# A change to a kernel

A Trainium2 kernel in Tile for eight cores. Each change is traced through the code before it is run; then its result is given, and at the end why.

## The inputs

From the reference program:

~~~python
D_MODEL = 2048
BATCH = 1
SEQ = 256
DEPTH = 2
N_MIXERS = 2
EPS = 1e-6
DA_HEADS = 8
DA_HEAD_DIM = 128
DA_V_DIM = 2 * DA_HEAD_DIM
DA_QK_WIDTH = DA_HEADS * 2 * DA_HEAD_DIM
DA_V_WIDTH = DA_HEADS * DA_V_DIM
ROPE_THETA = 500000.0
ROPE_DIM = DA_HEAD_DIM // 4
Q_BLOCK = 128
SSM_D_INNER = 2 * D_MODEL
SSM_HEAD_DIM = 64
SSM_HEADS = SSM_D_INNER // SSM_HEAD_DIM
SSM_GROUPS = 8
SSM_HPG = SSM_HEADS // SSM_GROUPS
SSM_D_STATE = 128
SSM_CONV = 4
SSM_CHUNK = 128
SSM_CONV_DIM = SSM_D_INNER + 2 * SSM_GROUPS * SSM_D_STATE
SSM_IN_DIM = SSM_D_INNER + SSM_CONV_DIM + SSM_HEADS
D_FF = 4 * D_MODEL
N_ATTN_LAYERS = (DEPTH + 1) // 2
N_SSM_LAYERS = DEPTH // 2
kernel_name = "hybrid_diffattn_mamba2_sqrelu"
_drawn_inputs = setup_float32
def setup_float32(seed: int = 0) -> dict:
    key = jax.random.key(0)
    ks = jax.random.split(key, 20)
    f32 = jnp.float32
    nrm = lambda k, shape, scale: jax.random.normal(k, shape, f32) * scale
    dt0 = jnp.exp(jax.random.uniform(ks[11], (N_SSM_LAYERS, SSM_HEADS), f32, math.log(1e-3), math.log(1e-1)))
    return {
        "x": nrm(ks[0], (BATCH, SEQ, D_MODEL), 1.0),
        "mixer_norm": 1.0 + nrm(ks[1], (DEPTH, D_MODEL), 0.02),
        "mlp_norm": 1.0 + nrm(ks[2], (DEPTH, D_MODEL), 0.02),
        "attn_w_qkv": nrm(ks[3], (N_ATTN_LAYERS, D_MODEL, 2 * DA_QK_WIDTH + DA_V_WIDTH), D_MODEL ** -0.5),
        "attn_q_norm": 1.0 + nrm(ks[4], (N_ATTN_LAYERS, DA_HEAD_DIM), 0.02),
        "attn_k_norm": 1.0 + nrm(ks[5], (N_ATTN_LAYERS, DA_HEAD_DIM), 0.02),
        "attn_lambda": nrm(ks[6], (N_ATTN_LAYERS, 4, DA_HEAD_DIM), 0.1),
        "attn_subln": 1.0 + nrm(ks[7], (N_ATTN_LAYERS, DA_V_DIM), 0.02),
        "attn_w_o": nrm(ks[8], (N_ATTN_LAYERS, DA_V_WIDTH, D_MODEL), DA_V_WIDTH ** -0.5),
        "ssm_w_in": nrm(ks[9], (N_SSM_LAYERS, D_MODEL, SSM_IN_DIM), D_MODEL ** -0.5),
        "ssm_conv_w": nrm(ks[10], (N_SSM_LAYERS, SSM_CONV, SSM_CONV_DIM), SSM_CONV ** -0.5),
        "ssm_conv_b": nrm(ks[12], (N_SSM_LAYERS, SSM_CONV_DIM), 0.02),
        "ssm_dt_bias": dt0 + jnp.log(-jnp.expm1(-dt0)),
        "ssm_a_log": jnp.log(jax.random.uniform(ks[13], (N_SSM_LAYERS, SSM_HEADS), f32, 1.0, 16.0)),
        "ssm_d": 1.0 + nrm(ks[14], (N_SSM_LAYERS, SSM_HEADS), 0.02),
        "ssm_norm": 1.0 + nrm(ks[15], (N_SSM_LAYERS, SSM_D_INNER), 0.02),
        "ssm_w_out": nrm(ks[16], (N_SSM_LAYERS, SSM_D_INNER, D_MODEL), SSM_D_INNER ** -0.5),
        "mlp_w1": nrm(ks[17], (DEPTH, D_MODEL, D_FF), D_MODEL ** -0.5),
        "mlp_w2": nrm(ks[18], (DEPTH, D_FF, D_MODEL), D_FF ** -0.5),
    }
def setup_float32(seed=0):
    import zlib
    import numpy as np
    out = dict(_drawn_inputs(seed))
    spreads = {}
    factors = {'attn_q_norm': 3.415,
     'attn_k_norm': 3.028,
     'attn_subln': 3.479,
     'ssm_conv_b': 4.205,
     'ssm_d': 8.0,
     'ssm_norm': 5.602}
    for name, (base, spread) in spreads.items():
        noise = np.random.default_rng([zlib.crc32(name.encode()), seed]).standard_normal(out[name].shape)
        drawn = base * np.exp(spread * noise) if base else spread * noise
        out[name] = __import__('jax').numpy.asarray(drawn.astype(out[name].dtype))
    for name, factor in factors.items():
        out[name] = (out[name] * factor).astype(out[name].dtype)
    return out
def setup_inputs():
    return {k: jnp.asarray(v).astype(jnp.bfloat16) for k, v in setup_float32(0).items()}
~~~

## The kernel

This version passes the check below. Parts that the changes do not touch are left out, as marked.

~~~python
import math
import ml_dtypes
import numpy as np
import concourse.bass as bass
from concourse import mybir
ALL = ("core_a", "core_b", "hbm")
BF = mybir.dt.bfloat16
F32 = mybir.dt.float32
ACT = mybir.ActivationFunctionType
ALU = mybir.AluOpType
GROUPS = [list(range(8))]
EPS = 1e-6
NEG = -1.0e30
LAM0 = 0.8 - 0.6 * math.exp(0.0)
# ... lines 15 to 25 left out
def _consts():
    i = np.arange(128)
    ident = np.eye(128)
# ... lines 29 to 33 left out
    ones = np.ones((128, 128))
    cb = np.concatenate([ident, tri, mask_kq, mask_qk, inv_d, ones, sel], axis=1)
# ... lines 36 to 38 left out
    cs = np.concatenate([c, c, -s, s], axis=1).reshape(2, 128, 64).transpose(1, 0, 2).reshape(128, 128)
    return cb.astype(ml_dtypes.bfloat16), np.ascontiguousarray(cs).astype(np.float32)
def kernel(tc, ins, outs):
    nc = tc.nc
    cb_np, cs_np = _consts()
    cb_d = nc.inline_tensor(cb_np, name="kconst_b")
    cs_d = nc.inline_tensor(cs_np, name="kconst_f")
    sync_info = mybir.DependencyInfo(mybir.DependencyClass.Sync, mybir.DependencyReason.DATA)
    with (
        tc.sbuf_pool(name="const", bufs=1) as cp,
        tc.sbuf_pool(name="wts", bufs=1) as wp,
        tc.sbuf_pool(name="act", bufs=2) as ap_,
        tc.psum_pool(name="pfill", bufs=3) as pfill,
        tc.psum_pool(name="pmm", bufs=3) as pmm,
        tc.psum_pool(name="paux", bufs=2) as paux,
        tc.manual_schedule(engines={mybir.EngineType.PE, mybir.EngineType.DVE, mybir.EngineType.Activation}),
# ... lines 55 to 62 stand in the diff
            clock[0] += ns
            while True:
                due = [e for e in pending if e[0] <= clock[0]]
                if not due:
                    return
                e = min(due, key=lambda e: e[0])
                pending.remove(e)
                e[1]()
        def later(ns, fn):
            e = [clock[0] + ns, fn]
            pending.append(e)
            return e
        def force(e):
            if e in pending:
                pending.remove(e)
                e[1]()
        def co(ns, gen):
            def step():
                w = next(gen, None)
                if w is not None:
                    later(w, step)
            later(ns, step)
# ... lines 85 to 89 left out
        def drive(gen):
            for ns in gen:
                tick(ns)
        def take(gen, ns):
            while ns > 0:
                w = next(gen, None)
                if w is None:
                    return
                ns -= w
                tick(w)
        def chain(*gens):
            for g in gens:
                yield from g() if callable(g) else g
# ... lines 103 to 117 stand in the diff
        def wload(out, in_, paced=True):
            d = nc.sync.dma_start(out=out, in_=in_)
            if paced and len(wloads) >= 3:
                tc.add_manual_dep(d.ins, wloads[-3].ins.name, sync_info, reason="pace")
            wloads.append(d)
        def kp(ap):
            return ap.rearrange("(k p) f -> p k f", p=128)
        wqk = wp.tile([128, 16, 512], BF, name="wqk", tag="wz")
        wv = wp.tile([128, 16, 256], BF, name="wv", tag="wv")
        wq_d = kp(ins["attn_w_qkv"][0])
        for kg in range(4):
# ... lines 129 to 167 stand in the diff
            (2, ins["ssm_norm"][0].rearrange("(c p) -> c p", p=128), 4),
            (6, cw[:, bass.ds(gpid * 128 + 4096, 128)], 4),
            (10, cw[:, bass.ds(gpid * 128 + 5120, 128)], 4),
        ):
# ... lines 172 to 183 stand in the diff
        x_own = [ap_.tile([16, 2048], BF, name=f"xown{h}", tag="send") for h in range(2)]
        for h in range(2):
            nc.gpsimd.dma_start(out=x_own[h][:], in_=x_d[bass.ds(gpid * 16 + 128 * h, 16), :])
        xg = wp.tile([128, 16, 256], BF, name="xg", tag="wbc")
        w1 = [None, None]
        w2 = [None, None]
        def load_mlp(l):
            w1[l] = wp.tile([128, 16, 1024], BF, name="w1")
            w2[l] = wp.tile([128, 8, 2048], BF, name="w2")
            d1, d2 = kp(ins["mlp_w1"][l]), kp(ins["mlp_w2"][l])
            for f in range(4):
                for kg in range(4):
                    ks = slice(4 * kg, 4 * kg + 4)
# ... lines 197 to 205 left out
        for _ in range(6):
            nc.tensor.matmul(wps[:], lhsT=warm[:], rhs=warm[:].unsqueeze(1).broadcast_to([128, 4, 128]), start=True, stop=True)
        nc.vector.memset(eps_t[:], EPS)
        xbc = cp.tile([128, 6, 259], BF, name="xbc")
        nc.vector.memset(xbc[:, :, 0:3], 0.0)
        identf = cp.tile([128, 128], F32, name="identf")
        nc.vector.tensor_copy(identf[:], ident)
        vec = cp.tile([128, 128], F32, name="vec")
        vps = aux_tile((128, 32), BF)
        nc.tensor.transpose(vps[:], vrows[:], ident[:32, :32])
        nc.vector.tensor_copy(vec[:, 0:32], vps[:])
        def vcol(key, c=0):
            return vec[:, vidx[key] + c:vidx[key] + c + 1]
        def rsqrt_act(out, in_, scale):
            nc.scalar.activation(out, in_, ACT.Ln, bias=eps_t[:out.shape[0]], scale=scale)
# ... lines 221 to 234 stand in the diff
                c = 4 * g + j
                nc.tensor.transpose(tp[:, j], xt[h][:, 128 * c:128 * c + 128], ident)
        def x_gain(h, g, tp):
            gain = vec[:, vidx[("mix", 0)] + 4 * g:vidx[("mix", 0)] + 4 * g + 4]
            nc.vector.tensor_tensor(xg[:, 4 * g:4 * g + 4, 128 * h:128 * h + 128], tp[:], gain.unsqueeze(2).broadcast_to([128, 4, 128]), ALU.mult)
        for g in range(4):
# ... lines 241 to 248 stand in the diff
            for k in range(16):
                nc.tensor.matmul(ps_qk[h][:], lhsT=xg[:, k, 128 * h:128 * h + 128], rhs=wqk[:, k], start=k == 0, stop=k == 15)
                yield 263
        vtile = fill_tile()
        def v_gen(h):
            ps_v[h] = vtile[:, 256 * h:256 * h + 256]
            for k in range(16):
                nc.tensor.matmul(ps_v[h], lhsT=xg[:, k, 128 * h:128 * h + 128], rhs=wv[:, k], start=k == 0, stop=k == 15)
                yield 131
        for _ in qk_gen(0):
            pass
        for _ in v_gen(0):
            pass
        gqk = cp.tile([128, 2, 128], F32, name="gqk")
# ... lines 263 to 284 stand in the diff
            for c in range(16):
                nc.tensor.transpose(tp[:, c], x_own[h][:, 128 * c:128 * c + 128], ident[:16, :16])
            h_own[h] = ap_.tile([128, 16, 16], F32, name=f"hown{h}", bufs=2)
            nc.vector.tensor_copy(h_own[h][:], tp[:])
        kT = cp.tile([128, 2, 256], F32, name="kT")
        vt = cp.tile([128, 2, 256], BF, name="vt")
        def attn_pre(h, mid=None):
            ssq = ap_.tile([128, 4], F32, name="ssq")
            sj = ap_.tile([128, 2, 128], F32, name="sj", tag="xw", bufs=1)
            for c in range(4):
                blk = ps_qk[h][:, 128 * c:128 * c + 128]
                nc.scalar.activation(sj[:, c % 2], blk, ACT.Square, accum_out=ssq[:, c:c + 1])
            r4 = ap_.tile([128, 4], F32, name="r4")
            nc.scalar.activation(r4[:], ssq[:], ACT.Ln, bias=eps_t[:], scale=rx2[h][:])
# ... lines 299 to 304 stand in the diff
            nsin = csf[:, h, 32:48].unsqueeze(1).broadcast_to([128, 4, 16])
            psin = csf[:, h, 48:64].unsqueeze(1).broadcast_to([128, 4, 16])
            nc.vector.tensor_tensor(t2[:, :, 0:16], qn[:, :, 16:32], nsin, ALU.mult)
# ... lines 308 to 315 stand in the diff
            return qn, r4
        def attn_v(h):
            nc.scalar.activation(vt[:, h], ps_v[h], ACT.Copy, scale=rx[h][:])
        def nop():
            pass
        def attn_core(h, qr, r4, hooks, res):
# ... lines 322 to 333 stand in the diff
            for c in range(2):
                nc.tensor.matmul(scv[:, c, 0:128 * nk], lhsT=qT[:, c], rhs=kT[:, c, 0:128 * nk], start=True, stop=False, skip_group_check=True)
                nc.tensor.matmul(scv[:, c, 128 * h:128 * h + 128], lhsT=ident, rhs=mask_qk, start=False, stop=True, skip_group_check=True)
            nmax = ap_.tile([128, 2], F32, name="nmax")
            nc.vector.reduce_max(nmax[:], scv[:, :, 0:128 * nk], axis=mybir.AxisListType.X, negate=True)
            nc.vector.tensor_tensor(nmax[:], nmax[:], r4[:, 0:2], ALU.mult)
            pe = ap_.tile([128, 2, 256], F32, name="pexp", tag="b2", bufs=4)
            psm = ap_.tile([128, 2], F32, name="psm")
            for c in range(2):
                nc.scalar.activation(pe[:, c, 0:128 * nk], scv[:, c, 0:128 * nk], ACT.Exp, bias=nmax[:, c:c + 1], scale=r4[:, c:c + 1], accum_out=psm[:, c:c + 1])
# ... lines 344 to 347 left out
            nc.vector.tensor_scalar(rho[:], psm[:, 0:1], rs[:, 1:2], nlam[:], ALU.mult, ALU.mult)
            am = ap_.tile([128, 256], BF, name="am", bufs=1)
            nc.vector.scalar_tensor_tensor(am[:, 0:128 * nk], pe[:, 1, 0:128 * nk], rho[:], pe[:, 0, 0:128 * nk], ALU.mult, ALU.add)
            r02 = ap_.tile([128, 1], F32, name="r02")
            nc.vector.tensor_scalar(r02[:], rs[:, 0:1], rs[:, 0:1], 1.0 / 256, ALU.mult, ALU.mult)
            hook("pre_aT")
            tp2 = aux_tile((128, 2, 128), BF)
            for j in range(nk):
                nc.tensor.transpose(tp2[:, j], am[:, 128 * j:128 * j + 128], ident)
# ... lines 357 to 371 stand in the diff
                for v in range(2):
                    nc.tensor.matmul(sp[:], lhsT=osq[:, v], rhs=ones[:, 0:1], start=v == 0, stop=v == 1)
                rr = ap_.tile([128, 1], F32, name="rr")
                nc.scalar.activation(rr[:], sp[:], ACT.Ln, bias=eps_t[:], scale=r02[:])
                nc.scalar.activation(rr[:], rr[:], ACT.Exp, scale=-0.5)
                nc.vector.tensor_scalar_mul(rr[:], rr[:], rs[:, 0:1])
                return rr[:]
            yield from tok_out(res, [oT[:, k] for k in range(2)], lambda k: wo[:, k], rr_fn)
        def tok_out(res, lts, wv_, scale_fn=None):
            send = ap_.tile([128, 2048], BF, name="send")
            n = len(lts)
            scale = None
            for j in range(4):
                ps = mm_tile()
# ... lines 386 to 390 left out
                dst = send[:, 512 * j:512 * j + 512]
# ... lines 392 to 398 left out
        class Exchange:
            def __init__(self, h, out_name="g", out_shape=(128, 8, 256), tag="g"):
                self.h = h
                self.recv = ap_.tile([128, 2048], BF, name="recv")
                self.g = ap_.tile(list(out_shape), BF, name=out_name, tag=tag)
                self.cm = tc.collective(replica_groups=GROUPS, shared_outs=[self.recv[:], self.g[:]], sems=2, stream=f"s{h}")
                self.cc = self.cm.__enter__()
            def a2a(self, send):
                s = self.cc.sems[0]
                inc = self.cc.remote_dma_broadcast_einops(self.recv[:], send[:], remote_sem=s, rearrange="R (S t) d -> S (R t) d")
                self.cc.wait_inc(s, inc, acquire=[self.recv[:]])
                return self.recv
            def ag(self, own, repeat):
                s = self.cc.sems[1]
                inc = self.cc.remote_dma_broadcast_einops(self.g[:], own, remote_sem=s, repeat=repeat)
                self.cc.wait_inc(s, inc, acquire=[self.g[:]])
                self.cm.__exit__(None, None, None)
            def ag_norm(self, hb):
# ... lines 417 to 429 stand in the diff
        def mean_sq(sq):
            ms = aux_tile((128, 16))
            for c in range(16):
                nc.tensor.matmul(ms[:], lhsT=inv_d, rhs=sq[:, c], start=c == 0, stop=c == 15)
            return ms
        def gain3(gkey):
            return vec[:, vidx[gkey]:vidx[gkey] + 16].unsqueeze(2).broadcast_to([128, 16, 16])
        def gather_mix(ex, gkey, res):
            h = ex.h
            hn_own, sq = own_sum(h, ex.recv)
# ... lines 440 to 446 left out
            hb = ap_.tile([128, 16, 16], BF, name="hb", bufs=1)
# ... lines 448 to 450 left out
        def gather_mlp(ex, gkey, res):
            h = ex.h
            hn_own, sq = own_sum(h, ex.recv)
            hb = ap_.tile([128, 16, 16], BF, name="hb", bufs=1)
            nc.vector.tensor_tensor(hb[:], hn_own[:], gain3(gkey), ALU.mult)
            res["g"] = ex.ag_norm(hb)
            yield 1100
            ms = mean_sq(sq)
            r2 = ap_.tile([128, 16], F32, name="rstd")
            nc.vector.tensor_scalar_add(r2[:], ms[:], EPS)
            nc.vector.reciprocal(r2[:], r2[:])
            sr = ap_.tile([128, 16], BF, name=f"selr{h}")
            nc.vector.tensor_tensor(sr[:], r2[:], sel, ALU.mult)
            selr[h] = sr[:]
        def mlp_up(l, g, res):
            hT = []
            for f2 in range(2):
                ps = mm_tile()
# ... lines 469 to 479 left out
        def mlp_down(l, res):
            yield from tok_out(res, res["hT"], lambda k: w2[l][:, k])
        qkB = qk_gen(1)
        def qk_b(n):
            for _ in range(n):
                next(qkB, None)
# ... lines 486 to 489 left out
        def xe(g):
            x_gain(1, g, tpx[g])
        qrA, r4A = attn_pre(0)
        attn_v(0)
# ... lines 494 to 522 stand in the diff
        def b_mid():
            for _ in range(12):
                next(vB)
            next(gatA)
        qrB, r4B = attn_pre(1, b_mid)
        drive(vB)
        attn_v(1)
        upA = mlp_up(0, rA["g"], rA)
        wz = wp.tile([128, 16, 512], BF, name="wz", tag="wz")
        wxs = wp.tile([128, 16, 512], BF, name="wxs")
        wbc = wp.tile([128, 16, 256], BF, name="wbc", tag="wbc")
# ... lines 534 to 550 left out
        exB = Exchange(1)
# ... lines 552 to 559 left out
        diag = wp.tile([128, 28, 128], BF, name="diag", tag="wv")
# ... lines 561 to 571 left out
        exA = Exchange(0)
        exA.a2a(rA["send"])
        xA, xB = {}, {}
        co(3800, gather_mix(exA, ("mix", 1), xA))
        drive(mlp_up(0, rB["g"], rB))
        settle()
        drive(mlp_down(0, rB))
        exB = Exchange(1)
        exB.a2a(rB["send"])
        def fm_gen(ps, wt, g, cs):
            for j, c in enumerate(cs):
# ... lines 583 to 595 stand in the diff
            return o, later(1500, last)
        def conv(h, cs):
# ... lines 598 to 606 stand in the diff
        def ssm_in(h, g, res):
            pr = fill_tile()
            for k in range(16):
                nc.tensor.matmul(pr[0:8, 0:128], lhsT=wdt[:, k], rhs=g[:, k], start=k == 0, stop=k == 15)
                yield 66
            dr = ap_.tile([8, 128], F32, name="dr", bufs=1)
            nc.vector.tensor_copy(dr[:], pr[0:8, 0:128])
            pbc = fill_tile()
            yield from fm_gen(pbc, wbc, g, (0, 1))
# ... lines 616 to 635 left out
            pa = aux_tile((128, 2, 8))
            nc.tensor.matmul(pa[:, 0], lhsT=tri, rhs=dtA[:], start=True, stop=True)
            if h == 0:
                nc.tensor.matmul(pa[:, 1], lhsT=ones, rhs=dtA[:], start=True, stop=True)
            na = ap_.tile([128, 8], F32, name="na")
            nc.vector.tensor_scalar_mul(na[:], pa[:, 0], -1.0)
            if h == 0:
                res["de"] = ap_.tile([128, 8], F32, name="de")
                nc.vector.tensor_tensor(res["de"][:], pa[:, 1], na[:], ALU.add)
# ... lines 645 to 651 stand in the diff
            mT = ap_.tile([128, 8, 128], BF, name="mT", tag="b2", bufs=4)
            pbs = []
            for g2 in range(2):
                pb = mm_tile()
                pbs.append(pb)
                for j in range(4):
                    hh = 4 * g2 + j
                    nc.tensor.matmul(pb[:, 128 * j:128 * j + 128], lhsT=dtA[:, hh:hh + 1].broadcast_to([128, 128]), rhs=tri, start=j == 0, stop=False, skip_group_check=True)
                nc.tensor.matmul(pb[:].rearrange("p (a b) -> p a b", a=4), lhsT=ident, rhs=mask_kq.unsqueeze(1).broadcast_to([128, 4, 128]), start=False, stop=True, skip_group_check=True)
                yield 530
            if h == 0:
                nc.scalar.activation(res["de"][:], res["de"][:], ACT.Exp)
            def dec_fn(g2):
                for j in range(4):
# ... lines 666 to 672 stand in the diff
            xs2 = fm_gen(px2, wxs, g, (2, 3))
            for _ in range(14):
                yield next(xs2)
            force(bl)
            pcb = aux_tile((128, 128))
            nc.tensor.matmul(pcb[:], lhsT=bT, rhs=cT, start=True, stop=True)
            cbT = ap_.tile([128, 128], BF, name="cbT", bufs=1)
            nc.scalar.copy(cbT[:], pcb[:])
            if h == 0:
                btp = aux_tile((128, 128), BF)
                nc.tensor.transpose(btp[:], bT, ident)
                res["bt"] = ap_.tile([128, 128], BF, name="bt", bufs=1)
                nc.scalar.copy(res["bt"][:], btp[:])
            yield from xs2
            nc.vector.tensor_copy(xcols(2, h), px2[:, 0:256].rearrange("p (c t) -> p c t", c=2))
            force(x0l)
            def m_fn():
                for g2 in range(2):
                    nc.vector.tensor_tensor(mT[:, 4 * g2:4 * g2 + 4], dec[:, 4 * g2:4 * g2 + 4], cbT[:].unsqueeze(1).broadcast_to([128, 4, 128]), ALU.mult)
# ... lines 692 to 714 stand in the diff
                for c in range(2):
                    nc.tensor.transpose(xtp[:, c], xs[i][:, c], ident)
                d = dt[:, 4 * i:4 * i + 4].unsqueeze(2).broadcast_to([128, 4, 64])
                nc.vector.tensor_tensor(xdt[:, 4 * i:4 * i + 4], xtp[:].rearrange("p c (b q) -> p (c b) q", b=2), d, ALU.mult)
                if h == 0:
                    de = res["de"][:, 4 * i:4 * i + 4].unsqueeze(2).broadcast_to([128, 4, 64])
                    nc.vector.tensor_tensor(xw[:, 4 * i:4 * i + 4], xdt[:, 4 * i:4 * i + 4], de, ALU.mult)
            xdt_half(0)
            yield 300
# ... lines 724 to 734 left out
            py = mm_tile()
            for c in range(4):
                dst = py[:, 128 * c:128 * c + 128]
                nc.tensor.matmul(dst, lhsT=diag[:, 24 + c], rhs=xs[c // 2][:, c % 2], start=True, stop=False, skip_group_check=True)
                if h == 1:
                    nc.tensor.matmul(dst, lhsT=yo[:, 2 * c:2 * c + 2].rearrange("p a b -> p (a b)"), rhs=ident, start=False, stop=False, skip_group_check=True)
                for b in range(2):
                    hh = 2 * c + b
                    nc.tensor.matmul(py[64 * b:64 * b + 64, 128 * c:128 * c + 128], lhsT=xdt[:, hh], rhs=mT[:, hh], start=False, stop=True, skip_group_check=True)
            if h == 0:
                pst = mm_tile()
                nc.tensor.matmul(pst[:], lhsT=res["bt"][:], rhs=xw[:].rearrange("p a b -> p (a b)"), start=True, stop=True)
                st = ap_.tile([128, 512], BF, name="st", bufs=1)
# ... lines 748 to 764 stand in the diff
            yg, ysq = done["y"]
            def rg_fn():
                pss = aux_tile((128, 1))
                for c in range(4):
                    nc.tensor.matmul(pss[:], lhsT=ysq[:, c], rhs=ones[:, 0:1], start=c == 0, stop=c == 3)
                rg = ap_.tile([128, 1], F32, name="rg")
                rsqrt_act(rg[:], pss[:], 1.0 / 512)
                return rg[:]
            yield from tok_out(out, [yg[c // 2][:, c % 2] for c in range(4)], lambda k: wout[k // 2][:, k % 2], rg_fn)
# ... lines 774 to 780 left out
        rA, rB = {}, {}
        exA = Exchange(0)
        zA = chain(ssm_z(0, gA, inA, 0), ssm_z(0, gA, inA, 1))
        take(zA, 600)
        co(0, ssm_core(0, inA, yA))
        drive(zA)
        drive(ssm_in(1, gB, inB))
        z0B = ssm_z(1, gB, inB, 0)
        take(z0B, 600)
        co(0, ssm_core(1, inB, yB))
        drive(z0B)
        while "y" not in yA:
# ... lines 793 to 804 stand in the diff
        co(1000, gather_mlp(exB, ("mlp", 1), rB))
        drive(mlp_down(1, rA))
        settle()
# ... lines 808 to 833 stand in the diff
~~~

## The check

Each version is built for the chip and then run in the instruction-level simulator with its race detector on. The run must end, and the outputs must be finite and agree with the reference within bounds. A version can fail by a data race, a semaphore race, a deadlock, NaN or inf, wrong values, a read of memory that it has not written, or a refusal by the build. The simulator fills memory that was never written with NaN and refuses most reads of bytes that still belong to an earlier tile. Tile gives a tile its slot at its first write; tiles of one tag take their slots in the order in which the code first writes them, while other ready work may be reordered; a deadlock over slots is found when the kernel is built.

## Change 1, to the kernel above

~~~diff
--- before.py
+++ after.py
@@ -55,8 +55,8 @@
     ):
         def mm_tile(shape=(128, 512), dt=F32):
             return pmm.tile(list(shape), dt, name="mm")
-        def fill_tile():
-            return pfill.tile([128, 512], F32, name="fl")
+        def fill_tile(shape=(128, 512), dt=F32):
+            return pfill.tile(list(shape), dt, name="fl")
         clock = [0.0]
         pending = []
         def tick(ns):
@@ -103,15 +103,18 @@
         def aux_tile(shape=(128, 512), dt=F32):
             return paux.tile(list(shape), dt, name="aux")
         cb = cp.tile([128, cb_np.shape[1]], BF, name="cb")
-        nc.scalar.dma_start(out=cb[:, 0:128], in_=cb_d[:, 0:128])
         ident, tri, mask_kq, mask_qk, inv_d, ones = [cb[:, 128 * j:128 * j + 128] for j in range(6)]
         sel = cb[:, 768:784]
         x_d = ins["x"][0]
         xt = [ap_.tile([128, 2048], BF, name=f"xt{h}", tag="g") for h in range(2)]
-        def load_x(h):
+        def load_x(h, engs):
             for j in range(2):
-                nc.sync.dma_start(out=xt[h][:, 1024 * j:1024 * j + 1024], in_=x_d[128 * h:128 * h + 128, 1024 * j:1024 * j + 1024])
-        load_x(0)
+                engs[j].dma_start(out=xt[h][:, 1024 * j:1024 * j + 1024], in_=x_d[128 * h:128 * h + 128, 1024 * j:1024 * j + 1024])
+        vrows = cp.tile([32, 128], BF, name="vrows")
+        nc.scalar.dma_start(out=vrows[:], in_=ins["mixer_norm"].rearrange("l (c p) -> (l c) p", p=128))
+        nc.scalar.dma_start(out=cb[:, 0:128], in_=cb_d[:, 0:128])
+        load_x(0, (nc.sync, nc.scalar))
+        nc.scalar.preload_act_table_set("natural_log_exp_and_others")
         pid = nc.sync.partition_id()
         gpid = nc.gpsimd.partition_id()
         wloads = []
@@ -129,39 +132,26 @@
             ks = slice(4 * kg, 4 * kg + 4)
             for j in range(2):
                 wload(wqk[:, ks, 256 * j:256 * j + 256], wq_d[:, ks, bass.ds(pid * 256 + 2048 * j, 256)], paced=False)
+        csf = cp.tile([128, 2, 64], F32, name="csf")
+        nc.sync.dma_start(out=csf[:], in_=cs_d[:, :].rearrange("p (h c) -> p h c", h=2))
+        bcv = cp.tile([128, 6, 128], BF, name="bcv")
+        nc.sync.dma_start(out=bcv[:, 0], in_=ins["attn_q_norm"][0].partition_broadcast(128))
+        nc.sync.dma_start(out=bcv[:, 1], in_=ins["attn_k_norm"][0].partition_broadcast(128))
         for kg in range(4):
             ks = slice(4 * kg, 4 * kg + 4)
             wload(wv[:, ks], wq_d[:, ks, bass.ds(pid * 256 + 4096, 256)], paced=False)
-        load_x(1)
+        load_x(1, (nc.sync, nc.sync))
+        nc.sync.dma_start(out=bcv[:, 2:6], in_=ins["attn_lambda"][0].rearrange("a b -> (a b)").partition_broadcast(128).rearrange("p (a b) -> p a b", a=4))
         nc.sync.dma_start(out=cb[:, 128:], in_=cb_d[:, 128:])
         wo = wp.tile([128, 2, 2048], BF, name="wo", tag="wo")
         wo_d = kp(ins["attn_w_o"][0])
         for k in range(2):
             for j in range(2):
                 wload(wo[:, k, 1024 * j:1024 * j + 1024], wo_d[:, k, 1024 * j:1024 * j + 1024])
-        csf = cp.tile([128, 2, 64], F32, name="csf")
-        nc.gpsimd.dma_start(out=csf[:], in_=cs_d[:, :].rearrange("p (h c) -> p h c", h=2))
-        bcv = cp.tile([128, 6, 128], BF, name="bcv")
-        nc.gpsimd.dma_start(out=bcv[:, 0], in_=ins["attn_q_norm"][0].partition_broadcast(128))
-        nc.gpsimd.dma_start(out=bcv[:, 1], in_=ins["attn_k_norm"][0].partition_broadcast(128))
-        vrows = cp.tile([32, 128], BF, name="vrows")
+        vidx = {("mix", 0): 0, ("mix", 1): 16, ("mlp", 0): 32, ("mlp", 1): 48}
         vrowsm = ap_.tile([32, 128], BF, name="vrowsm", tag="cbT", bufs=1)
-        r0 = 0
-        vidx = {}
-        def vload(key, src, rows, eng, split=None):
-            nonlocal r0
-            eng.dma_start(out=(vrowsm if r0 else vrows)[:], in_=src)
-            vidx[key] = r0
-            r0 += rows
-        vload("mix", ins["mixer_norm"].rearrange("l (c p) -> (l c) p", p=128), 32, nc.scalar)
-        vload("mlp", ins["mlp_norm"].rearrange("l (c p) -> (l c) p", p=128), 32, nc.scalar)
-        for l in range(2):
-            vidx[("mix", l)] = vidx["mix"] + 16 * l
-            vidx[("mlp", l)] = vidx["mlp"] + 16 * l
-        nc.scalar.preload_act_table_set("natural_log_exp_and_others")
-        nc.gpsimd.dma_start(out=bcv[:, 2:6], in_=ins["attn_lambda"][0].rearrange("a b -> (a b)").partition_broadcast(128).rearrange("p (a b) -> p a b", a=4))
-        vrows2 = cp.tile([32, 128], BF, name="vrows2")
-        vload2 = []
+        nc.gpsimd.dma_start(out=vrowsm[:], in_=ins["mlp_norm"].rearrange("l (c p) -> (l c) p", p=128))
+        vrows2 = cp.tile([36, 128], BF, name="vrows2")
         cw = ins["ssm_conv_w"][0]
         for r, src, rows in (
             (0, ins["attn_subln"][0].rearrange("(c p) -> c p", p=128), 2),
@@ -172,12 +162,11 @@
             nc.gpsimd.dma_start(out=vrows2[r:r + rows, :], in_=src)
         for t in range(4):
             nc.gpsimd.dma_start(out=vrows2[14 + 4 * t:18 + 4 * t, :], in_=cw[t, bass.ds(gpid * 512, 512)].rearrange("(c p) -> c p", p=128))
-        vidx.update({"subln": 64, "snorm": 66, "cwB": 70, "cwC": 74, "cw": 78})
-        cbias = cp.tile([1, 6, 128], BF, name="cbias")
         cbd = ins["ssm_conv_b"]
-        nc.gpsimd.dma_start(out=cbias[:, 0:4], in_=cbd[:, bass.ds(gpid * 512, 512)].rearrange("o (c p) -> o c p", p=128))
-        nc.gpsimd.dma_start(out=cbias[:, 4:5], in_=cbd[:, bass.ds(gpid * 128 + 4096, 128)].rearrange("o (c p) -> o c p", p=128))
-        nc.gpsimd.dma_start(out=cbias[:, 5:6], in_=cbd[:, bass.ds(gpid * 128 + 5120, 128)].rearrange("o (c p) -> o c p", p=128))
+        nc.gpsimd.dma_start(out=vrows2[30:34, :], in_=cbd[0, bass.ds(gpid * 512, 512)].rearrange("(c p) -> c p", p=128))
+        nc.gpsimd.dma_start(out=vrows2[34:35, :], in_=cbd[:, bass.ds(gpid * 128 + 4096, 128)])
+        nc.gpsimd.dma_start(out=vrows2[35:36, :], in_=cbd[:, bass.ds(gpid * 128 + 5120, 128)])
+        vidx.update({"subln": 64, "snorm": 66, "cwB": 70, "cwC": 74, "cw": 78, "cbias": 94})
         ssmv = cp.tile([128, 3, 8], BF, name="ssmv")
         for j, key in enumerate(("ssm_dt_bias", "ssm_a_log", "ssm_d")):
             nc.gpsimd.dma_start(out=ssmv[:, j], in_=ins[key][0].partition_broadcast(128))
@@ -221,14 +210,16 @@
             nc.scalar.activation(out, out, ACT.Exp, scale=-0.5)
         rx = [None, None]
         rx2 = [None, None]
-        def x_prep(h):
-            junk = ap_.tile([128, 2048], BF, name="junk", tag="recv")
-            ss = ap_.tile([128, 1], F32, name=f"ssx{h}", bufs=1)
-            nc.scalar.activation(junk[:], xt[h][:], ACT.Square, accum_out=ss[:])
-            rx[h] = ap_.tile([128, 1], F32, name=f"rx{h}", bufs=1)
-            rsqrt_act(rx[h][:], ss[:], 1.0 / 2048)
+        ssx = [cp.tile([128, 2], F32, name=f"ssx{h}") for h in range(2)]
+        def x_prep(h, j):
+            junk = ap_.tile([128, 1024], BF, name="junk", tag="recv")
+            nc.scalar.activation(junk[:], xt[h][:, 1024 * j:1024 * j + 1024], ACT.Square, accum_out=ssx[h][:, j:j + 1])
         def x_prep2(h):
-            rx2[h] = ap_.tile([128, 1], F32, name=f"rx2{h}", bufs=1)
+            rx[h] = cp.tile([128, 1], F32, name=f"rx{h}")
+            nc.vector.tensor_tensor(rx[h][:], ssx[h][:, 0:1], ssx[h][:, 1:2], ALU.add)
+            rsqrt_act(rx[h][:], rx[h][:], 1.0 / 2048)
+        def x_prep3(h):
+            rx2[h] = cp.tile([128, 1], F32, name=f"rx2{h}")
             nc.vector.tensor_scalar(rx2[h][:], rx[h][:], rx[h][:], 1.0 / 128, ALU.mult, ALU.mult)
         def x_transpose(h, g, tp):
             for j in range(4):
@@ -241,8 +232,10 @@
             tp = (mm_tile if g % 2 else aux_tile)((128, 4, 128), BF)
             x_transpose(0, g, tp)
             x_gain(0, g, tp)
-        x_prep(0)
+        x_prep(0, 0)
+        x_prep(0, 1)
         x_prep2(0)
+        x_prep3(0)
         ps_qk, ps_v = [None, None], [None, None]
         def qk_gen(h):
             ps_qk[h] = fill_tile()
@@ -263,22 +256,23 @@
         nc.vector.tensor_scalar_mul(gqk[:, 0], bcv[:, 0], 128 ** -0.5)
         nc.vector.tensor_copy(gqk[:, 1], bcv[:, 1])
         lsum = cp.tile([128, 2], F32, name="lsum")
-        ljunk = ap_.tile([128, 128], F32, name="ljunk", tag="t1", bufs=1)
-        for c in range(2):
-            nc.vector.scalar_tensor_tensor(ljunk[:], bcv[:, 2 + 2 * c], 1.0, bcv[:, 3 + 2 * c], ALU.mult, ALU.mult, accum_out=lsum[:, c:c + 1])
         lexp = cp.tile([128, 2], F32, name="lexp")
-        nc.scalar.activation(lexp[:], lsum[:], ACT.Exp)
         nlam = cp.tile([128, 1], F32, name="nlam")
-        nc.vector.tensor_tensor(nlam[:], lexp[:, 1:2], lexp[:, 0:1], ALU.subtract)
-        nc.vector.tensor_scalar_add(nlam[:], nlam[:], -LAM0)
+        def lam_a():
+            ljunk = ap_.tile([128, 128], F32, name="ljunk", tag="t1", bufs=1)
+            for c in range(2):
+                nc.vector.scalar_tensor_tensor(ljunk[:], bcv[:, 2 + 2 * c], 1.0, bcv[:, 3 + 2 * c], ALU.mult, ALU.mult, accum_out=lsum[:, c:c + 1])
+            nc.scalar.activation(lexp[:], lsum[:], ACT.Exp)
+        def lam_b():
+            nc.vector.tensor_tensor(nlam[:], lexp[:, 1:2], lexp[:, 0:1], ALU.subtract)
+            nc.vector.tensor_scalar_add(nlam[:], nlam[:], -LAM0)
         sgain = cp.tile([128, 2], F32, name="sgain")
         h_own = [None, None]
         def vec_rest():
-            vp = aux_tile((128, 64), BF)
-            nc.tensor.transpose(vp[:, 0:30], vrows2[0:30, :], ident[:30, :30])
-            nc.tensor.transpose(vp[:, 32:64], vrowsm[:], ident[:32, :32])
-            nc.vector.tensor_copy(vec[:, 64:94], vp[:, 0:30])
-            nc.vector.tensor_copy(vec[:, 32:64], vp[:, 32:64])
+            vp = aux_tile((128, 68), BF)
+            nc.tensor.transpose(vp[:, 0:32], vrowsm[:], ident[:32, :32])
+            nc.tensor.transpose(vp[:, 32:68], vrows2[:], ident[:36, :36])
+            nc.vector.tensor_copy(vec[:, 32:100], vp[:])
             nc.vector.tensor_scalar_mul(sgain[:], vec[:, vidx["subln"]:vidx["subln"] + 2], 1.0 - LAM0)
         def own_residual(h):
             tp = aux_tile((128, 16, 16), BF)
@@ -299,6 +293,8 @@
             nc.scalar.activation(r4[:], r4[:], ACT.Exp, scale=-0.5)
             qn = ap_.tile([128, 4, 128], F32, name="qn", tag="b2", bufs=4)
             nc.vector.tensor_tensor(qn[:].rearrange("p (a c) b -> p a c b", a=2), ps_qk[h][:].rearrange("p (a c b) -> p a c b", a=2, c=2), gqk[:].unsqueeze(2).broadcast_to([128, 2, 2, 128]), ALU.mult)
+            if mid is not None:
+                mid()
             t1 = ap_.tile([128, 4, 32], F32, name="t1", bufs=1)
             t2 = ap_.tile([128, 4, 32], F32, name="t2", bufs=1)
             cosb = csf[:, h, 0:32].unsqueeze(1).broadcast_to([128, 4, 32])
@@ -308,8 +304,6 @@
             nc.vector.tensor_tensor(t2[:, :, 16:32], qn[:, :, 0:16], psin, ALU.mult)
             nc.vector.tensor_tensor(t1[:], qn[:, :, 0:32], cosb, ALU.mult)
             nc.vector.tensor_tensor(qn[:, :, 0:32], t1[:], t2[:], ALU.add)
-            if mid is not None:
-                mid()
             nc.vector.tensor_scalar_mul(r4[:], r4[:], rx[h][:])
             for c in range(2, 4):
                 nc.vector.tensor_scalar_mul(qn[:, c], qn[:, c], r4[:, c:c + 1])
@@ -322,12 +316,14 @@
             hook = lambda name: hooks.get(name, nop)()
             yield 0
             nk = h + 1
-            tp = aux_tile((128, 4, 128))
-            for c in range(4):
-                nc.tensor.transpose(tp[:, c], qr[:, c], identf[:])
+            tq, tk = aux_tile((128, 2, 128)), aux_tile((128, 2, 128))
+            for c in range(2):
+                nc.tensor.transpose(tq[:, c], qr[:, c], identf[:])
+            for c in range(2):
+                nc.tensor.transpose(tk[:, c], qr[:, 2 + c], identf[:])
             qT = ap_.tile([128, 2, 128], F32, name="qT", bufs=1)
-            nc.vector.tensor_copy(qT[:], tp[:, 0:2])
-            nc.scalar.copy(kT[:, :, 128 * h:128 * h + 128], tp[:, 2:4])
+            nc.vector.tensor_copy(qT[:], tq[:])
+            nc.scalar.copy(kT[:, :, 128 * h:128 * h + 128], tk[:])
             hook("pre_scores")
             sc = mm_tile()
             scv = sc[:].rearrange("p (c k) -> p c k", c=2)
@@ -357,15 +353,15 @@
             aT = ap_.tile([128, 2, 128], BF, name="aT", bufs=1)
             nc.vector.tensor_copy(aT[:, 0:nk], tp2[:, 0:nk])
             hook("pre_o")
-            op = aux_tile((128, 2, 128))
+            op = [aux_tile((128, 128)) for _ in range(2)]
             for v in range(2):
                 for j in range(nk):
-                    nc.tensor.matmul(op[:, v], lhsT=vt[:, j, 128 * v:128 * v + 128], rhs=aT[:, j], start=j == 0, stop=j == nk - 1)
+                    nc.tensor.matmul(op[v][:], lhsT=vt[:, j, 128 * v:128 * v + 128], rhs=aT[:, j], start=j == 0, stop=j == nk - 1)
             oT = ap_.tile([128, 2, 128], BF, name="oT")
+            osq = ap_.tile([128, 2, 128], BF, name="osq", bufs=1)
             for v in range(2):
-                nc.vector.tensor_scalar_mul(oT[:, v], op[:, v], sgain[:, v:v + 1])
-            osq = ap_.tile([128, 2, 128], BF, name="osq", bufs=1)
-            nc.scalar.activation(osq[:], op[:], ACT.Square)
+                nc.vector.tensor_scalar_mul(oT[:, v], op[v][:], sgain[:, v:v + 1])
+                nc.scalar.activation(osq[:, 1 - v], op[1 - v][:], ACT.Square)
             hook("pre_out")
             def rr_fn():
                 sp = aux_tile((128, 1))
@@ -417,13 +413,15 @@
                 self.ag(hb[:].rearrange("p c t -> p (c t)"), "R p c -> S p R c")
                 return self.g[:].rearrange("p r (c t) -> p c r t", c=16)
         selr = [sel, sel]
-        def own_sum(h, recv):
+        def own_sum(h, recv, square=True):
             ps = aux_tile((128, 16, 16))
             for c in range(16):
                 nc.tensor.matmul(ps[:, c], lhsT=recv[:, 128 * c:128 * c + 128], rhs=selr[h], start=True, stop=True)
             hn_own = ap_.tile([128, 16, 16], F32, name=f"hown{h}", bufs=2)
             nc.vector.tensor_tensor(hn_own[:], ps[:], h_own[h][:], ALU.add)
             h_own[h] = hn_own
+            if not square:
+                return hn_own, None
             sq = ap_.tile([128, 16, 16], BF, name="sq", bufs=1)
             nc.scalar.activation(sq[:], hn_own[:], ACT.Square)
             return hn_own, sq
@@ -494,29 +492,31 @@
         def a_pre_scores():
             xb(0)
             xb(1)
+            x_prep(1, 0)
             xe(0)
+            lam_a()
         def a_exp():
-            x_prep(1)
+            x_prep(1, 1)
             xe(1)
+            lam_b()
             qk_b(4)
             vec_rest()
         def a_pre_aT():
             xb(2)
             xb(3)
-            xe(2)
             qk_b(3)
         def a_pre_o():
-            xe(3)
-            qk_b(2)
-        def a_pre_out():
-            own_residual(0)
-            own_residual(1)
-            x_prep2(1)
+            xe(2)
             qk_b(2)
         exA = Exchange(0)
         rA, rB = {}, {}
-        drive(attn_core(0, qrA, r4A, {"pre_scores": a_pre_scores, "exp": a_exp, "pre_aT": a_pre_aT, "pre_o": a_pre_o, "pre_out": a_pre_out}, rA))
+        drive(attn_core(0, qrA, r4A, {"pre_scores": a_pre_scores, "exp": a_exp, "pre_aT": a_pre_aT, "pre_o": a_pre_o}, rA))
         exA.a2a(rA["send"])
+        xe(3)
+        x_prep2(1)
+        x_prep3(1)
+        own_residual(0)
+        own_residual(1)
         qk_b(16)
         vB = v_gen(1)
         gatA = gather_mlp(exA, ("mlp", 0), rA)
@@ -583,13 +583,21 @@
                 for k in range(16):
                     nc.tensor.matmul(ps[:, 128 * j:128 * j + 128], lhsT=wt[:, k, 128 * c:128 * c + 128], rhs=g[:, k], start=k == 0, stop=k == 15)
                     yield 66
-        def silu(ps, name, bufs=2):
-            w = ap_.tile([128, 256], F32, name="sw", bufs=3)
-            nc.vector.tensor_scalar_max(w[:], ps, -40.0)
-            e = ap_.tile([128, 256], F32, name="se", bufs=3)
+        def silu_in(w, ps, cs):
+            if cs is None:
+                nc.vector.tensor_scalar_max(w[:], ps, -40.0)
+            else:
+                for j, c in enumerate(cs):
+                    nc.vector.tensor_scalar(w[:, 128 * j:128 * j + 128], ps[:, 128 * j:128 * j + 128], vcol("cbias", c), -40.0, ALU.add, ALU.max)
+        def sigmoid(e, w):
             nc.scalar.activation(e[:], w[:], ACT.Exp, scale=-1.0)
             nc.scalar.activation(e[:], e[:], ACT.Ln, bias=1.0)
             nc.scalar.activation(e[:], e[:], ACT.Exp, scale=-1.0)
+        def silu(ps, cs, name, bufs=2):
+            w = ap_.tile([128, 256], F32, name="sw", bufs=2)
+            silu_in(w, ps, cs)
+            e = ap_.tile([128, 256], F32, name="se", bufs=2)
+            sigmoid(e, w)
             o = ap_.tile([128, 2, 128], BF, name=name, bufs=bufs)
             def last():
                 nc.vector.tensor_tensor(o[:].rearrange("p a b -> p (a b)"), w[:], e[:], ALU.mult)
@@ -598,9 +606,8 @@
             ps = mm_tile()
             for j, c in enumerate(cs):
                 dst = ps[:, 128 * j:128 * j + 128]
-                nc.tensor.matmul(dst, lhsT=cbias[:, c], rhs=ones[0:1, :], start=True, stop=False)
                 for t in range(4):
-                    nc.tensor.matmul(dst, lhsT=diag[:, 4 * c + t], rhs=xbc[:, c, t + 128 * h:t + 128 * h + 128], start=False, stop=t == 3)
+                    nc.tensor.matmul(dst, lhsT=diag[:, 4 * c + t], rhs=xbc[:, c, t + 128 * h:t + 128 * h + 128], start=t == 0, stop=t == 3)
             return ps[:, 0:256]
         def xcols(c, h):
             return xbc[:, c:c + 2, 3 + 128 * h:131 + 128 * h]
@@ -645,7 +652,7 @@
             else:
                 res["ea"] = ap_.tile([128, 8], F32, name="ea")
                 nc.scalar.activation(res["ea"][:], pa[:, 0], ACT.Exp)
-            res["b"], bl = silu(conv(h, (4, 5)), "bcT")
+            res["b"], bl = silu(conv(h, (4, 5)), (4, 5), "bcT")
             yield 660
             bT, cT = res["b"][:, 0], res["b"][:, 1]
             dec = ap_.tile([128, 8, 128], BF, name="dec", tag="b2", bufs=4)
@@ -666,7 +673,7 @@
                     hh = 4 * g2 + j
                     nc.scalar.activation(dec[:, hh], pbs[g2][:, 128 * j:128 * j + 128], ACT.Exp, bias=na[:, hh:hh + 1])
             dec_fn(0)
-            res["x0"], x0l = silu(conv(h, (0, 1)), "xs0")
+            res["x0"], x0l = silu(conv(h, (0, 1)), (0, 1), "xs0")
             yield 660
             dec_fn(1)
             px2 = fill_tile()
@@ -692,23 +699,20 @@
             res["m"] = m_fn
             res["mT"] = mT
         def ssm_z(h, g, res, i):
-            gn = vec[:, vidx["snorm"]:vidx["snorm"] + 4]
             pz = fill_tile()
             yield from fm_gen(pz, wz, g, (2 * i, 2 * i + 1))
-            zs, l = silu(pz[:, 0:256], f"zs{i}", 1)
-            def last():
-                force(l)
-                zg = ap_.tile([128, 2, 128], BF, name=f"zg{i}", bufs=1)
-                nc.vector.tensor_tensor(zg[:], zs[:], gn[:, 2 * i:2 * i + 2].unsqueeze(2).broadcast_to([128, 2, 128]), ALU.mult)
-                res[f"z{i}"] = (zs, zg)
-            res[f"zl{i}"] = later(1550, last)
+            w = ap_.tile([128, 256], F32, name=f"zw{i}", bufs=1)
+            silu_in(w, pz[:, 0:256], None)
+            e = ap_.tile([128, 256], F32, name=f"ze{i}", bufs=1)
+            sigmoid(e, w)
+            res[f"z{i}"] = (w, e, clock[0] + 1600)
         state = [None]
         def ssm_core(h, res, done):
             dt, mT = res["dt"], res["mT"]
             bT, cT = res["b"][:, 0], res["b"][:, 1]
             xdt = ap_.tile([128, 8, 64], BF, name="xdt", bufs=1)
             xw = ap_.tile([128, 8, 64], BF, name="xw", bufs=1) if h == 0 else None
-            res["x1"], x1l = silu(conv(h, (2, 3)), "xs1")
+            res["x1"], x1l = silu(conv(h, (2, 3)), (2, 3), "xs1")
             xs = [res["x0"], res["x1"]]
             def xdt_half(i):
                 xtp = aux_tile((128, 2, 128), BF)
@@ -748,17 +752,25 @@
                 nc.scalar.copy(st[:], pst[:])
                 state[0] = st
             yield 700
-            while not ("zl0" in res and "zl1" in res):
-                yield 500
-            yg, ysq = [], ap_.tile([128, 4, 128], BF, name="ysq", bufs=1)
-            pyv = py[:].rearrange("p (i c t) -> p i c t", i=2, c=2)
+            gn = vec[:, vidx["snorm"]:vidx["snorm"] + 4]
+            ysq = ap_.tile([128, 4, 128], BF, name="ysq", bufs=1)
+            yg, tg = [], []
+            as3 = lambda t: t[:].rearrange("p (c t) -> p c t", c=2)
             for i in range(2):
-                force(res[f"zl{i}"])
+                while f"z{i}" not in res:
+                    yield 200
+                w, e, _ = res[f"z{i}"]
+                nc.vector.tensor_tensor(w[:], py[:, 256 * i:256 * i + 256], w[:], ALU.mult)
+                t = ap_.tile([128, 2, 128], F32, name=f"tg{i}", bufs=1)
+                nc.vector.tensor_tensor(t[:], as3(w), gn[:, 2 * i:2 * i + 2].unsqueeze(2).broadcast_to([128, 2, 128]), ALU.mult)
+                tg.append(t)
+            for i in range(2):
+                yield max(0, res[f"z{i}"][2] - clock[0])
                 y = ap_.tile([128, 2, 128], BF, name=f"yg{i}", bufs=1)
-                nc.vector.tensor_tensor(y[:], pyv[:, i], res[f"z{i}"][1][:], ALU.mult)
+                nc.vector.tensor_tensor(y[:], tg[i][:], as3(res[f"z{i}"][1]), ALU.mult)
                 yg.append(y)
             for i in range(2):
-                nc.vector.tensor_tensor(ysq[:, 2 * i:2 * i + 2], pyv[:, i], res[f"z{i}"][0][:], ALU.mult)
+                nc.vector.tensor_tensor(ysq[:, 2 * i:2 * i + 2], as3(res[f"z{i}"][0]), as3(res[f"z{i}"][1]), ALU.mult)
             nc.scalar.activation(ysq[:], ysq[:], ACT.Square)
             done["y"] = (yg, ysq)
         def ssm_out(done, out):
@@ -793,12 +805,12 @@
             tick(100)
         drive(ssm_out(yA, rA))
         exA.a2a(rA["send"])
+        co(3400, gather_mlp(exA, ("mlp", 1), rA))
         drive(ssm_z(1, gB, inB, 1))
         while "y" not in yB:
             tick(100)
         drive(ssm_out(yB, rB))
         settle()
-        drive(gather_mlp(exA, ("mlp", 1), rA))
         exB = Exchange(1)
         exB.a2a(rB["send"])
         drive(mlp_up(1, rA["g"], rA))
@@ -808,26 +820,73 @@
         exA = Exchange(0, "full", (128, 2048))
         exA.a2a(rA["send"])
         drive(mlp_up(1, rB["g"], rB))
-        def finish(ex):
-            h, recv = ex.h, ex.recv
+        def store(h, full, cs):
+            nc.sync.dma_start(out=outs[0][0, 128 * h:128 * h + 128, cs], in_=full[:, cs])
+        def residual_bf(h):
             hb = ap_.tile([128, 16, 16], BF, name="hb", bufs=1)
             nc.vector.tensor_copy(hb[:], h_own[h][:])
+            return hb
+        def finish_a():
+            own_sum(0, exA.recv, square=False)
+            hb = residual_bf(0)
+            yield 1000
             fo = ap_.tile([16, 2048], BF, name="fo", tag="send")
-            for j in range(4):
+            for j in range(2):
+                tp = fill_tile((16, 8, 128), BF)
+                for c in range(8):
+                    nc.tensor.transpose(tp[:, c], hb[:, 8 * j + c], ident)
+                (nc.vector.tensor_copy if j else nc.scalar.copy)(fo[:, 1024 * j:1024 * j + 1024], tp[:].rearrange("p a b -> p (a b)"))
+            exA.ag(fo[:], "R t d -> S (R t) d")
+            store(0, exA.g, slice(0, 2048))
+        co(1500, finish_a())
+        hT = rB["hT"]
+        send = ap_.tile([128, 2048], BF, name="send")
+        recv = ap_.tile([128, 2048], BF, name="recv")
+        full = ap_.tile([128, 2048], BF, name="full", tag="g")
+        fo = wp.tile([16, 2048], BF, name="fo", tag="wz")
+        pieces = (slice(0, 1536), slice(1536, 2048))
+        def down_b(js):
+            for j in js:
                 ps = mm_tile()
-                for c in range(4):
-                    nc.tensor.matmul(ps[0:16, 128 * c:128 * c + 128], lhsT=hb[:, 4 * j + c], rhs=ident, start=c == 0, stop=False, skip_group_check=True)
-                nc.tensor.matmul(ps[0:16], lhsT=selr[h], rhs=recv[:, 512 * j:512 * j + 512], start=False, stop=True, skip_group_check=True)
-                if j % 2:
-                    nc.vector.tensor_copy(fo[:, 512 * j:512 * j + 512], ps[0:16])
+                for k in range(8):
+                    nc.tensor.matmul(ps[:], lhsT=hT[k], rhs=w2[1][:, k, 512 * j:512 * j + 512], start=k == 0, stop=k == 7)
+                    yield 263
+                if j == 3:
+                    nc.scalar.copy(send[:, 1536:1792], ps[:, 0:256])
+                    nc.vector.tensor_copy(send[:, 1792:2048], ps[:, 256:512])
+                elif j % 2 == 0:
+                    nc.scalar.copy(send[:, 512 * j:512 * j + 512], ps[:])
                 else:
-                    nc.scalar.copy(fo[:, 512 * j:512 * j + 512], ps[0:16])
-            ex.ag(fo[:], "R t d -> S (R t) d")
-            nc.sync.dma_start(out=outs[0][0, 128 * h:128 * h + 128, :], in_=ex.g[:])
-            yield 0
-        co(1500, finish(exA))
-        drive(mlp_down(1, rB))
+                    nc.vector.tensor_copy(send[:, 512 * j:512 * j + 512], ps[:])
+        drive(down_b((0, 1)))
         settle()
-        exB = Exchange(1, "full", (128, 2048))
-        exB.a2a(rB["send"])
-        drive(finish(exB))
+        hb = residual_bf(1)
+        pso = []
+        for j in range(4):
+            ps = fill_tile((16, 512)) if j < 3 else aux_tile((16, 512))
+            for c in range(4):
+                nc.tensor.matmul(ps[:, 128 * c:128 * c + 128], lhsT=hb[:, 4 * j + c], rhs=ident, start=c == 0, stop=False, skip_group_check=True)
+            pso.append(ps)
+        cm = tc.collective(replica_groups=GROUPS, shared_outs=[recv[:], full[:]], sems=4, stream="s1")
+        cc = cm.__enter__()
+        def a2a_piece(i):
+            cs = pieces[i]
+            inc = cc.remote_dma_broadcast_einops(recv[:, cs], send[:, cs], remote_sem=cc.sems[i], rearrange="R (S t) d -> S (R t) d")
+            cc.wait_inc(cc.sems[i], inc, acquire=[recv[:, cs]])
+        def finish_piece(i):
+            cs = pieces[i]
+            for j in ((0, 1, 2), (3,))[i]:
+                c0 = 512 * j
+                nc.tensor.matmul(pso[j][:], lhsT=selr[1], rhs=recv[:, c0:c0 + 512], start=False, stop=True, skip_group_check=True)
+                (nc.vector.tensor_copy if j == 1 else nc.scalar.copy)(fo[:, c0:c0 + 512], pso[j][:])
+            inc = cc.remote_dma_broadcast_einops(full[:, cs], fo[:, cs], remote_sem=cc.sems[2 + i], repeat="R t d -> S (R t) d")
+            cc.wait_inc(cc.sems[2 + i], inc, acquire=[full[:, cs]])
+        drive(down_b((2,)))
+        a2a_piece(0)
+        drive(down_b((3,)))
+        a2a_piece(1)
+        finish_piece(0)
+        finish_piece(1)
+        cm.__exit__(None, None, None)
+        for i in range(2):
+            store(1, full, pieces[i])
~~~

### Trace

1. Hunks in order.
- `fill_tile` takes a shape and dtype (pool `pfill`, 3 banks).
- Start-up loads: `vrows`, `cb`, `xt` halves, `csf` and `bcv` change queue; the table preload moves.
- `vrows2` grows to 36 rows, `cbias` goes, and `vidx` gains `"cbias": 94`.
- `x_prep` is split into halves writing `ssx[h]`; `junk` becomes [128,1024], tag `recv`; `x_prep3` is new.
- `lam_a`/`lam_b` are deferred; `vec_rest` uses one [128,68] tile.
- `attn_pre` calls `mid` earlier.
- `attn_core`: `tq`/`tk` and `op` become pairs of `aux` tiles.
- `own_sum` gains `square`.
- The attention hooks change: `xe(2)` and `xe(3)` move, and `own_residual` leaves the `pre_out` hook.
- `silu` takes the bias and its scratch drops to 2 slots; `conv` drops the bias matmul.
- `ssm_z` keeps `zw`/`ze`; `ssm_core` gates on them.
- `gather_mlp` for A becomes a coroutine; the tail is rewritten with piecewise exchanges.

2. Vector rows. `vrows2` rows are subln 0-1, snorm 2-5, cwB 6-9, cwC 10-13, cw 14-29, bias 30-33, 34 and 35: 36 rows, all written. The transposes put `vrowsm` in columns 0-31 and `vrows2` in 32-67 of `vp`, and `vec[:, 32:100]` receives 68 columns. So mlp is at 32, subln at 64 and cbias at 94-99. Both counts are even, so the bf16 transpose writes whole words, as the Trainium skill's PSUM page requires. These agree with `vidx`.

3. Norm halves. `x_prep(0, 0)` and `(0, 1)` write both `ssx` columns before `x_prep2(0)` adds them. For half 1, `x_prep(1, 0)` is in `a_pre_scores`, `(1, 1)` in `a_exp`, and `x_prep2(1)` follows the drive. `rx[1]` is first needed by `attn_pre(1, b_mid)`, which is later. Is `nlam` ready? `lam_b` runs in hook `exp`; its printed reader is `rho`, after the exponentials. The exact position of that hook call is in lines left out, so nothing is rested on it.

4. `aux` pairs. `tq` and `tk` take both slots and are drained by `nc.vector.tensor_copy(qT[:], tq[:])` and the scalar copy before `pre_scores`. For `op`, `tp2` has been read by the `aT` copy, and `xe(2)` has just run in `pre_o`. The tile kind that `xb` picks is in lines left out.

5. The moved `own_residual`: what storage waited on it? Its transposes read `x_own[h]`, declared `ap_.tile([16, 2048], ..., tag="send")` for h = 0 and 1. Pool `ap_` has `bufs=2`. The two GPSIMD loads write both tiles at start-up, so tag `send` has no free slot from then on. The only printed reader is `nc.tensor.transpose(tp[:, c], x_own[h][:, ...], ident[:16, :16])` in `own_residual`, so each slot is freed only after sixteen transposes.

6. Who asks for the third `send` tile? `tok_out` has `send = ap_.tile([128, 2048], BF, name="send")` with no tag, so its tag is `send` too. Its first write is the evacuation into `dst = send[:, 512 * j:...]`. Before the change, `a_pre_out` called `own_residual(0)` and `own_residual(1)` at `hook("pre_out")`, ahead of `yield from tok_out(...)`. After it, `drive(attn_core(...))` exhausts `tok_out`, then comes `exA.a2a(rA["send"])`, and only later `own_residual(0)`.

7. Can the transposes slip ahead? `tc.manual_schedule(engines={PE, DVE, Activation})` covers PE, so the tensor instructions keep the written order. Run `tok_out`:
- j=0 fills one `mm` slot; its evacuation to `send` waits for a `send` slot.
- j=1 and j=2 fill at most two more of the three `mm` slots, fewer if `tpx[3]` still holds one, since `xe(3)` has also moved behind the drive.
- j=3 needs a fourth `mm` tile, whose slot is freed only by an evacuation into `send`.

PE stops there. The `own_residual` transposes stand behind it, the `send` slot waits on those transposes, and the evacuation waits on the slot. The cycle is PE → `mm` slot → evacuation → `send` slot → PE. It has nothing to do with timing or with other cores.

8. Could the slots open another way? A third slot would be needed, but `x_own` names no `bufs` of its own and the pool default is 2. The scalar or vector evacuation cannot be bypassed, as matmul output leaves PSUM only through those engines. The cycle stays.

9. Remaining places: `silu` scratch. With 2 slots, is a third `sw` written before the first's `last`? Between the `bcT` and `xs0` calls stand 660 + 2×530 = 1720 ns against `later(1500, last)`, and `force(bl)`, `force(x0l)` precede `ssm_core`'s call. At most two are open.

10. Gating algebra: `w` becomes py·z, `tg` is w·gain, `yg` is tg·e, `ysq` is w·e squared, the same product as before. `zw1` of half B is written only after `while "y" not in yA`. In `conv`, `start=t == 0` for j=1 clears the bank's bits when the j=0 sum is complete, so that sum survives.

11. Tail: `pso` uses three fill banks and one aux bank, each opened by `start=c == 0` and closed with `stop=True` after receipt. `a2a_piece(i)` uses sems 0-1 and the gather 2-3, one per transfer. `fo` reuses tag `wz`, whose last `wz` readers are in `ssm_z`. No fault is found there from the printed lines.

12. Weighing: the tag `send` cycle is certain on every schedule, lies in the first attention half, and would be met when the kernel is built, before any value is computed. Nothing else found competes with it. The forecast is a deadlock over slots.

Verdict before the run: it deadlocks (chance of passing: 4 in 100).

### Result

The version deadlocked.

~~~text
concourse.bass_interp.DeadlockException: Deadlock detected!
Tile mm_443 (needed by I-444, InstMatmult from kernel.py::383) is waiting for a slot of tag 'mm' (without tag= or offset=, a tile's tag is its name) of pool 'pmm' (bufs=3); all of that tag's slots are held by mm_402, mm_428, mm_439.
Tile send_427 (needed by I-438, InstActivation from kernel.py::389) is waiting for a slot of tag 'send' (without tag= or offset=, a tile's tag is its name) of pool 'act' (bufs=2); all of that tag's slots are held by xown0_173, xown1_174.
Tile wbc_569 (needed by I-572, InstDMACopy from kernel.py::122) is waiting for a slot of tag 'wbc' (without tag= or offset=, a tile's tag is its name) of pool 'wts' (bufs=1); all of that tag's slots are held by xg_177.
If the tiles on a line above must be live at the same time, raise bufs= for their tag or give some of them another tag.
Core 0, ins I-445, InstMatmult from kernel.py::383 deadlocked waiting for instruction I-444, InstMatmult from kernel.py::383 to start in instruction I-445
Core 0, ins I-446, InstActivation from kernel.py::389 deadlocked waiting for instruction I-445, InstMatmult from kernel.py::383 to complete in instruction I-446
Core 0, ins I-446, InstActivation from kernel.py::389 deadlocked waiting for instruction I-438, InstActivation from kernel.py::389 to start in instruction I-446
Core 0, ins I-448, InstMatmult from kernel.py::383 deadlocked waiting for instruction I-444, InstMatmult from kernel.py::383 to start in instruction I-448
Core 0, ins I-450, InstTensorScalarPtr from kernel.py::391 deadlocked waiting for instruction I-449, InstMatmult from kernel.py::383 to complete in instruction I-450
Core 0, ins I-450, InstTensorScalarPtr from kernel.py::391 deadlocked waiting for instruction I-442, InstTensorScalarPtr from kernel.py::391 to start in instruction I-450
Core 0, ins I-450, InstTensorScalarPtr from kernel.py::391 deadlocked waiting for instruction I-444, InstMatmult fro
~~~

## Trying a fix

Steps 5 to 7 found this: `send_427` waits on `xown0_173` and `xown1_174`, and `mm_443` on `mm_402`, `mm_428`, `mm_439`. A repair must read both `x_own` tiles before `tok_out` first writes `send`; the old hook point does so without more SBUF.

~~~diff
--- before.py
+++ after.py
@@ -509,13 +509,14 @@
             xe(2)
             qk_b(2)
+        def a_pre_out():
+            own_residual(0)
+            own_residual(1)
         exA = Exchange(0)
         rA, rB = {}, {}
-        drive(attn_core(0, qrA, r4A, {"pre_scores": a_pre_scores, "exp": a_exp, "pre_aT": a_pre_aT, "pre_o": a_pre_o}, rA))
+        drive(attn_core(0, qrA, r4A, {"pre_scores": a_pre_scores, "exp": a_exp, "pre_aT": a_pre_aT, "pre_o": a_pre_o, "pre_out": a_pre_out}, rA))
         exA.a2a(rA["send"])
         xe(3)
         x_prep2(1)
         x_prep3(1)
-        own_residual(0)
-        own_residual(1)
         qk_b(16)
         vB = v_gen(1)
~~~

Both `send` slots are released before the evacuations ask for one. The residual transposes take `aux` slots whose `op` tiles already have their readers written. `mm_402`, likely `tpx[3]`, still holds one `mm` slot until `xe(3)`, but two others can rotate through `tok_out`. No space is added. The remaining risk is a second fault hidden so far, in the `zw`/`ze` reuse or the piecewise tail, since the build never got past the first attention half. Chance of passing: 77 in 100.

The patched version passed the check.

The pass confirms that reading both `x_own` tiles at `pre_out` ends the wait over slots, and no second fault showed; the patched version was not run on a chip. The patch cures the fault. It gives up one part of the change, the residual transposes behind the first exchange. Another tag for `x_own` is a second place to mend, so "A repair must read both `x_own` tiles before `tok_out` first writes `send`" is too strong. That `mm_402` is `tpx[3]` stays a guess at left-out lines.

## Why change 1 failed

The deciding rule, that a tile takes a slot at its first write and tiles of one tag share `bufs` slots, comes from the message and the stated check. `tc.manual_schedule` keeps the written order on the tensor queue, so a last reader written too late cannot slip ahead. Before the change, the two `own_residual` calls ran at `hook("pre_out")`, in front of `yield from tok_out(...)`, and so freed both slots in time. The hook itself is still there, but change 1 gives it nothing to run.

On a chip. The build stops while the instructions are being ordered, so no program exists and nothing reaches a chip.

The trace in hindsight. Steps 5 to 7 decided it. One statement in step 7 is wrong: "PE stops there", said of j=3. The message stops at the tile of j=2; the tiles of j=0 and j=1 hold two `mm` slots and an older tile holds the third. Step 7 had allowed for this with "fewer if `tpx[3]` still holds one". Steps 3 and 4 rightly left the hook position and the tile kind of `xb` to left-out lines. Step 10 covered `zw1` but not `zw0`. Step 1 is wrong that `vrows` and `cb` change queue: both stay on the queues they had and only `vrows` and the first part of `cb` move in the order, while `vrowsm`, which it does not list, goes from the scalar queue to GPSIMD. Step 3 is wrong that `attn_pre(1, b_mid)` is the first to need `rx[1]`: `x_prep3(1)` reads it first, directly after `x_prep2(1)`, so the order still holds. The patched version keeps the `silu`, `ssm_z` and tail code, so the doubts of steps 9 to 11 produced no fault in that run.

To carry over. When a call that holds the last readers of a tile is moved later under a manual order, list every other tile that shares its tag and check that each one first written between the old place and the new one still finds a free slot among the tag's `bufs`; count the PSUM slots held across the same stretch.
